# A change to a kernel

A Trainium2 kernel in Tile. Each change is traced through the code before it is run; then its result is given, and at the end why.

## The inputs

From the reference program:

~~~python
D_MODEL = 1024
BATCH = 1
SEQ = 1024
DEPTH = 2
CHUNK = 64
Q_BLOCK = 128
CONV_K = 4
EPS = 1e-6
GLA_HEADS = 4
GLA_DK = 64
GLA_DV = 128
GLA_QK = GLA_HEADS * GLA_DK
GLA_WIDTH = GLA_HEADS * GLA_DV
GLA_GATE_RANK = 16
GLA_GATE_TEMP = 16.0
DIFF_HEADS = 4
DIFF_DH = 64
DIFF_DV = 2 * DIFF_DH
DIFF_QK = DIFF_HEADS * 2 * DIFF_DH
DIFF_WIDTH = DIFF_HEADS * DIFF_DV
MIX_WIDTH = GLA_WIDTH + DIFF_WIDTH
GLA_CONV_WIDTH = 2 * GLA_QK + GLA_WIDTH
SPLIT_SIZES = (GLA_QK, GLA_QK, GLA_WIDTH, GLA_GATE_RANK, GLA_WIDTH,
               DIFF_QK, DIFF_QK, DIFF_WIDTH, DIFF_WIDTH)
IN_WIDTH = 2 * GLA_QK + 2 * GLA_WIDTH + GLA_GATE_RANK + 2 * DIFF_QK + 2 * DIFF_WIDTH
DEPTH_2 = 1
MLA_HEADS = 8
MLA_Q_LORA = 256
MLA_KV_LORA = 128
MLA_NOPE_DIM = 64
MLA_ROPE_DIM = 32
MLA_V_DIM = 64
ROPE_THETA = 10000.0
SC_DIM = 256
SC_WIDTH = 3
SSD_HEADS = 4
SSD_HEAD_DIM = 64
SSD_GROUPS = 2
SSD_STATE = 128
SSD_CONV_WIDTH = 4
SSD_CHUNK = 128
FFN_DIM = 2816
FFN_CONV_WIDTH = 3
NORM_EPS = 1e-6
def setup_inputs(seed=0):
    out = dict(first_inputs(seed))
    for name, value in second_inputs(seed + 1).items():
        if name != "x":
            out[name + "_2"] = value
    return out
def setup_inputs(seed=0):
    import zlib
    import numpy as np
    out = dict(_drawn_inputs(seed))
    spreads = {}
    factors = {'norm_g': 5.982,
     'b_gk': 8.0,
     'gla_norm_g': 8.0,
     'qn_g': 8.0,
     'kn_g': 8.0,
     'lam_q1': 5.635,
     'lam_k1': 4.347,
     'lam_q2': 4.485,
     'lam_k2': 5.793,
     'diff_norm_g': 8.0,
     'norm_mix_post_2': 28.408,
     'norm_ffn_pre_2': 20.184,
     'norm_ffn_post_2': 40.248,
     'mla_q_norm_2': 8.0,
     'mla_kv_norm_2': 8.0,
     'ssd_conv_b_2': 25.193,
     'ssd_d_2': 62.608,
     'ssd_norm_2': 37.64,
     'ffn_conv_b_2': 19.897,
     'ssd_dt_bias_2': 8.0,
     'ssd_a_log_2': 5.022}
    for name, (base, spread) in spreads.items():
        noise = np.random.default_rng([zlib.crc32(name.encode()), seed]).standard_normal(out[name].shape)
        drawn = base * np.exp(spread * noise) if base else spread * noise
        out[name] = __import__('jax').numpy.asarray(drawn.astype(out[name].dtype))
    for name, factor in factors.items():
        out[name] = (out[name] * factor).astype(out[name].dtype)
    return out
~~~

## The kernel

This version passes the check below. Parts that the changes do not touch are left out, as marked.

~~~python
import math
from contextlib import ExitStack
import numpy as np
import concourse.bass as bass
import concourse.tile as tile
from concourse import mybir
from concourse.masks import make_identity
F32 = mybir.dt.float32
F32R = mybir.dt.float32r
BF16 = mybir.dt.bfloat16
I32 = mybir.dt.int32
AF = mybir.ActivationFunctionType
ALU = mybir.AluOpType
AX = mybir.AxisListType
PSUM = bass.MemoryType.PSUM
DRAM = bass.MemoryType.DRAM
P = 128
D = 1024
S = 1024
KT = D // P
HALF = 512
NF = 22
WR = 2
EPS = 1e-6
NEG = -1.0e30
MAGIC = float(0x5F3759DF)
PI_SAFE = 3.1415925
def _vec_index():
    off, idx = 0, {}
    def put(name, n):
        nonlocal off
        idx[name] = off
        off += n
# ... lines 34 to 60 left out
VIDX, NVEC = _vec_index()
def build(ctx, tc, io, out, upto=99, dbg=None):
    nc = tc.nc
    V, A, T, G = nc.vector, nc.scalar, nc.tensor, nc.gpsimd
    const = ctx.enter_context(tc.tile_pool(name="const", bufs=1))
    wpool = ctx.enter_context(tc.tile_pool(name="wpool", bufs=2))
    small = ctx.enter_context(tc.tile_pool(name="small", bufs=4))
    dpool = ctx.enter_context(tc.tile_pool(name="dpool", bufs=1, space=DRAM))
    vec = const.tile([P, NVEC], F32, name="vec")
    nc.sync.dma_start(vec, io["vec"])
    def col(name, i=0, p0=0, p1=P):
        j = VIDX[name] + i
        return vec[p0:p1, j:j + 1]
    def col_block(name):
        return vec[:, VIDX[name]:VIDX[name] + KT]
    ident = const.tile([P, P], F32, name="ident")
    make_identity(nc, ident)
    n8 = const.tile([P, 1], F32, name="n8")
    G.memset(n8, -0.125)
    n96 = const.tile([P, 1], F32, name="n96")
    G.memset(n96, -(96.0 ** -0.5))
    ident_b = const.tile([P, P], BF16, name="ident_b")
    V.tensor_copy(ident_b, ident)
    ones_d = const.tile([P, P], F32, name="ones_d")
    G.memset(ones_d, 1.0 / D)
    ones_h = const.tile([P, P], F32, name="ones_h")
    G.memset(ones_h, 1.0 / 128)
    ones_q = const.tile([P, P], F32, name="ones_q")
    G.memset(ones_q, 1.0 / 256)
    bones = const.tile([P, P], F32, name="bones")
# ... lines 91 to 93 left out
    half_q = const.tile([1, P], BF16, name="half_q")
    G.memset(half_q, 0.0)
    G.memset(half_q[:, 0:64], 1.0)
    half_k = const.tile([1, P], BF16, name="half_k")
    G.memset(half_k, 0.0)
    G.memset(half_k[:, 64:128], NEG)
    tri = const.tile([P, P], BF16, name="tri")
    G.memset(tri, 0.0)
    G.affine_select(out=tri, in_=tri, compare_op=ALU.is_ge, fill=NEG, base=0, pattern=[[-1, P]], channel_multiplier=1)
    trit = const.tile([P, P], BF16, name="trit")
    G.memset(trit, 0.0)
    G.affine_select(out=trit, in_=trit, compare_op=ALU.is_ge, fill=NEG, base=0, pattern=[[1, P]], channel_multiplier=-1)
    def rows(shape=(P, S), dt=F32):
        return dpool.tile(list(shape), dt)
    def transpose(dst, src):
        n = src.shape[0]
        T.transpose(dst, src, ident[:n, :n])
    def load_w(src, kt, m=P, pool=None, tag="w", bufs=3):
        hi, lo = ((pool or wpool).tile([P, kt, m], F32R, tag=tag + e, name="w" + e, bufs=bufs) for e in "hl")
        n = kt * m
        fh, fl = (t.rearrange("p k m -> p (k m)") for t in (hi, lo))
        for a in range(0, n, HALF):
            b = min(n, a + HALF)
            raw = wpool.tile([P, HALF], F32, tag="wr", name="wr", bufs=WR)[:, :b - a]
            nc.sync.dma_start(raw, src[:, a:b])
            with tc.high_priority():
                A.activation(fh[:, a:b], raw, AF.Copy)
                V.tensor_tensor(fl[:, a:b], raw, fh[:, a:b].bitcast(F32), ALU.subtract)
        return hi, lo
    def mm3(ps, w, r, start, stop):
        (wh, wl), (rh, rl) = w, r
        T.matmul(ps, wh, rh, start=start, stop=False)
        T.matmul(ps, wh, rl, start=False, stop=False)
        T.matmul(ps, wl, rh, start=False, stop=stop)
    def split(hi, lo, src):
        A.activation(hi, src, AF.Copy)
        V.tensor_tensor(lo, src, hi.bitcast(F32), ALU.subtract)
    def rstd_y(pss, dsts, y):
        b = pss[0].shape[1] // 32
        n = b * len(pss)
        x, xh, t = (small.tile([P, 32], F32, tag=f"nw{i}", name=f"nw{i}", bufs=2)[:, :n] for i in range(3))
        for i, (ps, d) in enumerate(zip(pss, dsts)):
# ... lines 136 to 139 left out
        for _ in range(3):
# ... lines 141 to 143 left out
    def spread(dst, y):
        V.transpose(out=dst, in_=y.unsqueeze(2).to_broadcast([P, y.shape[1], 32]))
    def rstd(pss, dsts):
        b = pss[0].shape[1] // 32
        y = small.tile([P, 32], F32, tag="nw3", name="nw3", bufs=2)[:, :b * len(pss)]
        rstd_y(pss, dsts, y)
        for i, d in enumerate(dsts):
            spread(d, y[:, i * b:(i + 1) * b])
    def softmax_rows(bank, dst, nk, ncol, passes, mask, sums):
        scs = []
        mx = small.tile([P, 2], F32, tag="mx", name="mx")
        nb = small.tile([P, 1], F32, tag="nb", name="nb")
        for i, n0 in enumerate(range(0, nk, HALF)):
            n1 = min(nk, n0 + HALF)
            last = n1 == nk
            sc = bank()
            for e, (lw, r) in enumerate(passes):
                T.matmul(sc[:, :n1 - n0], lw, r[:, n0:n1], start=e == 0, stop=e == len(passes) - 1 and not last)
            if last:
                T.matmul(sc[:, n1 - n0 - P:n1 - n0], mask[0], mask[1], start=False, stop=True)
            V.reduce_max(mx[:, i:i + 1], sc[:, :n1 - n0], axis=AX.X)
            scs.append((sc, n0, n1))
        two = len(scs) == 2
        V.scalar_tensor_tensor(nb, mx[:, 0:1], mx[:, 1:2] if two else mx[:, 0:1], ncol[0], ALU.max, ALU.mult)
        for i, (sc, n0, n1) in enumerate(scs):
            A.activation(dst[:, n0:n1], sc[:, :n1 - n0], AF.Exp, bias=nb, scale=ncol[1], accum_out=sums[:, i:i + 1])
        if two:
            V.tensor_tensor(sums[:, 0:1], sums[:, 0:1], sums[:, 1:2], ALU.add)
    def silu2(t, z):
        A.activation(t, z, AF.Tanh, scale=0.5)
        V.scalar_tensor_tensor(z, t, 1.0, z, ALU.add, ALU.mult)
    def hsl(hf):
        return slice(hf * HALF, (hf + 1) * HALF)
    hpool = ExitStack()
    hp = hpool.enter_context(tc.tile_pool(name="H", bufs=1, side="right"))
    HT = [[hp.tile([P, KT, HALF], F32R, name=f"H{e}{hf}") for e in "hl"] for hf in range(2)]
    def hk(k, c0, c1):
        hf, o = divmod(c0, HALF)
        return tuple(t[:, k, o:o + c1 - c0] for t in HT[hf])
    def gemm_cols(ps, w, c0, c1, m=P):
        hi, lo = w
        for k in range(KT):
            mm3(ps, (hi[:, k, :m], lo[:, k, :m]), hk(k, c0, c1), k == 0, k == KT - 1)
# ... lines 187 to 189 left out
    def norm_split(t, xm, k, c0, c1, r, gcol, shift=None):
        V.scalar_tensor_tensor(t, xm, gcol(k), r, ALU.mult, ALU.mult)
        hi, lo = hk(k, c0, c1)
        if shift is None:
            split(hi, lo, t)
        else:
            A.activation(hi, t, AF.Identity, bias=shift(k))
            V.scalar_tensor_tensor(lo, t, shift(k), hi.bitcast(F32), ALU.add, ALU.subtract)
    mods = [[const.tile([P, KT], F32, name=f"mod{l}{p}") for p in range(3)] for l in range(2)]
    g1s = [const.tile([P, KT], F32, name=f"g1_{l}") for l in range(2)]
    PRE = (2, 4, 5)
    pre = {}
    pres = ExitStack()
    with ExitStack() as es:
        prep = pres.enter_context(tc.tile_pool(name="prep", bufs=1, space=PSUM, reuse_waits="tile"))
        pool = es.enter_context(tc.tile_pool(name="init", bufs=1))
        psp = es.enter_context(tc.tile_pool(name="initp", bufs=2, space=PSUM, reuse_waits="tile"))
        xt = [pool.tile([P, S], F32, name=f"x{k}") for k in range(KT)]
        crow = pool.tile([P, D], F32, name="crow")
# ... lines 209 to 212 left out
        ct = small.tile([P, KT], F32, tag="ct", name="ct")
        cact = small.tile([P, KT], F32, tag="ct", name="ct")
        A.activation(ct, cv, AF.Tanh, scale=0.5)
        V.scalar_tensor_tensor(ct, ct, 1.0, cv, ALU.add, ALU.mult)
        V.tensor_scalar(cact, ct, 0.5, None, ALU.mult)
        t = pool.tile([P, S], F32, tag="sq0", name="sq0", bufs=2)
        A.activation(t, crow, AF.Tanh, scale=0.5)
        V.scalar_tensor_tensor(crow, t, 1.0, crow, ALU.add, ALU.mult)
        for j in PRE:
            pre[j] = [prep.tile([P, HALF], F32, name=f"pre{j}{hf}") for hf in range(2)]
        pss = pre[PRE[-1]]
        for k in range(KT):
            t = pool.tile([P, S], F32, tag="sq0", name="sq0", bufs=2)
# ... lines 226 to 228 left out
        rs = [pool.tile([P, HALF], F32, name=f"rs{hf}") for hf in range(2)]
        rstd(pss, rs)
        wi = {}
        for k in range(KT):
            wt = pool.tile([P, D], F32, tag="adw", name="adw", bufs=4)
            nc.sync.dma_start(wt, io["w_scale0"][k])
            ac = small.tile([P, 1], F32, tag="ac", name="ac")
# ... lines 236 to 238 left out
            wt = pool.tile([P, KT, P], F32, tag="adw", name="adw", bufs=4)
            nc.sync.dma_start(wt, io["w_shift0"][k])
            ps = psp.tile([P, 1], F32, tag="ax", name="adaps")
# ... lines 242 to 247 left out
            for hf in range(2):
                t = pool.tile([P, HALF], F32, tag="nt", name="nt", bufs=2)
# ... lines 250 to 253 left out
    g.sel2 = const.tile([4, 2, P], F32, name="sel2")
    V.tensor_copy(g.sel2.rearrange("p g (j c) -> p (g j) c", c=64), ident[0:4, 0:4].unsqueeze(2).to_broadcast([4, 4, 64]))
    od = dpool.tile([KT, P, S], F32, name="od")
    mixers = ExitStack()
    L = mixers.enter_context(tc.tile_pool(name="L", bufs=1, reuse_waits="tile"))
    def wk(dt=F32, shape=(P, S)):
        return L.tile(list(shape), dt, tag="w", name="w", bufs=8)
    def sh(dt=F32, shape=(P, HALF)):
        return L.tile(list(shape), dt, tag="s", name="s", bufs=6)
    def big(tag, dt=F32, shape=(P, S)):
        return L.tile(list(shape), dt, tag=tag, name=tag, bufs={"p": 4, "ev": 2, "z": 2}.get(tag, 1))
    def long():
        return L.tile([P, HALF], F32, tag="acc", name="acc", bufs=2)
    preu = {}
    for j in PRE:
        preu[j] = wk()
        for hf in range(2):
            A.activation(preu[j][:, hsl(hf)], pre[j][hf], AF.Copy)
    pres.close()
    pm = mixers.enter_context(tc.tile_pool(name="pm", bufs=1, space=PSUM, reuse_waits="tile"))
    pc = mixers.enter_context(tc.tile_pool(name="pc", bufs=3, space=PSUM, reuse_waits="tile"))
    pt = mixers.enter_context(tc.tile_pool(name="pt", bufs=2, space=PSUM, reuse_waits="tile"))
    px = mixers.enter_context(tc.tile_pool(name="px", bufs=1, space=PSUM, reuse_waits="tile"))
    g.one_mm = False
    turns = {}
    def turn(name, n):
        turns[name] = (turns.get(name, -1) + 1) % n
        return turns[name]
    def mm_tile():
        return pm.tile([P, HALF], F32, tag="mb" if not g.one_mm and turn("mm", 2) else "ma", name="mm")
    def sc_tile():
        if g.one_mm and turn("sc", 4) == 3:
            return pm.tile([P, HALF], F32, tag="mb", name="sc")
        return pc.tile([P, HALF], F32, tag="sc", name="sc")
    def proj_steps(src, dst):
        w = load_w(src, KT)
        for hf in range(2):
            ps = mm_tile()
            gemm_cols(ps, w, hf * HALF, (hf + 1) * HALF)
            A.activation(dst[:, hsl(hf)], ps, AF.Copy)
            yield
    def proj(src, dst):
        for _ in proj_steps(src, dst):
            pass
    def tokens(dst, src, scale=1.0):
        for q in range(2):
            ps = pt.tile([P, 4, P], F32, tag="tp", name="tp")
            for i in range(4):
                transpose(ps[:, i, :], src[:, (4 * q + i) * P:(4 * q + i + 1) * P])
            A.activation(dst[:, 4 * q:4 * q + 4, :], ps, AF.Copy, scale=scale)
    def silu2(z):
        for hf in range(2):
            t, zh = sh(), z[:, hsl(hf)]
            A.activation(t, zh, AF.Tanh, scale=0.5)
            V.scalar_tensor_tensor(zh, t, 1.0, zh, ALU.add, ALU.mult)
    def group_rstd(src, ones, c0=0, c1=S):
        pss, rs = [], []
        for a in range(c0, c1, HALF):
            n = min(HALF, c1 - a)
            ps = pt.tile([P, HALF], F32, tag="tp", name="ms")[:, :n]
# ... lines 314 to 322 left out
    def headnorm(o, ones, gcol, z, dst, c0=0, c1=S, direct=False):
        rs = group_rstd([o], ones, c0, c1)
        for i, r in enumerate(rs):
            a = c0 + i * HALF
            b = a + r.shape[1]
            V.scalar_tensor_tensor(r, o[:, a:b], gcol, r, ALU.mult, ALU.mult)
            V.tensor_tensor(r, r, z[:, a:b], ALU.mult)
            if direct:
                split(*hk(dst, a, b), r)
            else:
                nc.sync.dma_start(od[dst][:, a:b], r)
    def load_o(k, c0, c1):
        raw = sh()[:, :c1 - c0]
        nc.sync.dma_start(raw, od[k][:, c0:c1])
        split(*hk(k, c0, c1), raw)
    def sumsq(acc, src, first):
        if first:
            A.activation(acc, src, AF.Square)
        else:
            t = sh()[:, :acc.shape[1]]
            A.activation(t, src, AF.Square)
            V.tensor_tensor(acc, acc, t, ALU.add)
    def col_mean(acc):
        ps = px.tile([P, HALF], F32, tag="ax", name="nps")[:, :acc.shape[1]]
        T.matmul(ps, ones_d, acc, start=True, stop=True)
        return ps
    def slabs(tiles, n):
        return [t[:, a:a + n] for t in tiles for a in range(0, S, n)][:KT]
# ... lines 351 to 354 left out
    def ada_later():
        if not later:
            return
        l, part, k = later.pop(0)
        ac = small.tile([P, 2], F32, tag="ac2", name="ac")
        for i in range(2):
            wt = sh()
            nc.sync.dma_start(wt, io["w_ada1"][3 * l + part - 2, k, i])
            V.scalar_tensor_tensor(wt, wt, 0.5, cact2[:, hsl(i)], ALU.mult, ALU.mult, accum_out=ac[:, i:i + 1])
        b = VIDX[f"b_ada{l}"] + part * KT + k
        V.scalar_tensor_tensor(mods[l][part][:, k:k + 1], ac[:, 0:1], vec[:, b:b + 1], ac[:, 1:2], ALU.add, ALU.add)
    def layer(l, xsrc, xdst):
        lam_init = 0.8 - 0.6 * math.exp(-0.3 * l)
        win = io["w_in"][l]
        def conv_silu(j, ci):
            u = preu.pop(j, None) if l == 0 else None
            if u is None:
                u = big("p")
                proj(win[j], u)
            acc = wk()
            cw = lambda tap: col(f"conv{l}", tap * 8 + ci)
            A.activation(acc, u, AF.Copy, scale=cw(3))
            for s in (1, 2, 3):
                V.scalar_tensor_tensor(acc[:, s:], u[:, :S - s], cw(3 - s), acc[:, s:], ALU.mult, ALU.add)
            silu2(acc)
            return acc
        lv = VIDX[f"lam{l}"]
        lp = small.tile([64, 2], F32, tag="lp", name="lp")
        V.tensor_tensor(lp[:, 0:1], vec[0:64, lv:lv + 1], vec[0:64, lv + 1:lv + 2], ALU.mult)
        V.tensor_tensor(lp[:, 1:2], vec[0:64, lv + 2:lv + 3], vec[0:64, lv + 3:lv + 4], ALU.mult)
        lps = px.tile([P, 2], F32, tag="ax", name="ax")
        T.matmul(lps, ones_d[0:64], lp, start=True, stop=True)
        le = small.tile([P, 2], F32, tag="le", name="le")
        A.activation(le, lps, AF.Exp, scale=float(D))
        nlam = const.tile([P, 1], F32, name=f"nlam{l}")
        V.scalar_tensor_tensor(nlam, le[:, 1:2], -lam_init, le[:, 0:1], ALU.add, ALU.subtract)
        dg = const.tile([P, 1], F32, name=f"dg{l}")
        V.tensor_scalar(dg, col(f"diff_g{l}"), 0.5 * (1.0 - lam_init), None, ALU.mult)
        gg = const.tile([P, 1], F32, name=f"gg{l}")
        V.tensor_scalar(gg, col(f"gla_g{l}"), 0.5, None, ALU.mult)
        graw = wpool.tile([P, KT, 16], F32, tag="wr", name="wr", bufs=WR)
        nc.sync.dma_start(graw, io["w_glr"][l].rearrange("p (k m) -> p k m", k=KT))
        gw = wpool.tile([P, KT, 32], F32R, tag="gw", name="gw", bufs=1)
# ... lines 398 to 400 left out
        for hf in range(2):
# ... lines 402 to 408 left out
        GQ, GK, GV, GZ, DQ, DK, DV, DZ = 0, 2, 4, 8, 12, 16, 20, 24
        def gla_pair(p):
            mn = wk()
            ab = wk()
            for hf in range(2):
                ps = px.tile([P, HALF], F32, tag="ax", name="ax")
# ... lines 415 to 426 left out
            a = L.tile([P, 16], F32, tag="ga", name="ga", bufs=2)
# ... lines 428 to 442 left out
            for t in range(8):
                for c in range(2):
                    n = 2 * t + c
                    rs = slice(64 * c, 64 * c + 64)
                    ups = px.tile([P, 2, P], F32, tag="ax", name="ax")
# ... lines 448 to 450 left out
                    for j in range(2):
                        hs = slice(64 * j, 64 * j + 64)
                        if n == 0:
                            V.tensor_copy(cur[hs], ups[hs, j, :])
                        else:
                            V.scalar_tensor_tensor(cur[hs], prev[hs], a[hs, n:n + 1], ups[hs, j, :], ALU.mult, ALU.add)
                    prev = cur
            qc = conv_silu(GQ + p, p)
            os_ = [wk(), wk()]
            for qt in range(4):
                qb = big(("ah", "al")[qt % 2], F32, (P, 4, 2, 64))
                G.memset(qb[0:64, :, 1, :], 0.0)
                G.memset(qb[64:128, :, 0, :], 0.0)
                for j in range(2):
                    hs = slice(64 * j, 64 * j + 64)
                    A.activation(qb[hs, :, j, :], qc[hs, qt * 256:(qt + 1) * 256].rearrange("p (c t) -> p c t", t=64), AF.Copy, scale=0.0625)
                ops = px.tile([P, 4, 2, 64], F32, tag="ax", name="ax")
                for c in range(4):
# ... lines 469 to 478 left out
        def diff_prep(h):
            res = Ns()
            def qk(j, gname):
                u = big("ev")
                proj(win[j + h], u)
                for i, r in enumerate(group_rstd([u], bones)):
                    V.scalar_tensor_tensor(u[:, hsl(i)], u[:, hsl(i)], col(gname), r, ALU.mult, ALU.mult)
                return u
            k = qk(DK, f"kn{l}")
            res.kh = [wk(F32R), wk(F32R)]
            res.kl = wk(F32R)
            for m in range(2):
                a, b = slice(64 * m, 64 * m + 64), slice(64 - 64 * m, 128 - 64 * m)
                A.activation(res.kh[m][a], k[a], AF.Copy)
                V.tensor_tensor(res.kl[a], k[a], res.kh[m][a].bitcast(F32), ALU.subtract)
                nc.gpsimd.dma_start(res.kh[m][b], res.kh[m][a])
            q = qk(DQ, f"qn{l}")
            res.q = [wk(F32R), wk(F32R)]
            for m in range(2):
                a, b = slice(64 * m, 64 * m + 64), slice(64 - 64 * m, 128 - 64 * m)
                A.activation(res.q[m][a], q[a], AF.Copy)
                V.tensor_tensor(res.q[m][b], q[a], res.q[m][a].bitcast(F32), ALU.subtract)
            v = big("ev")
            proj(win[DV + h], v)
            res.vh = big("vh", F32R, (P, 8, P))
            res.vl = big("vl", F32R, (P, 8, P))
            for qd in range(2):
                ps = pt.tile([P, 4, P], F32, tag="tp", name="tp")
                for i in range(4):
                    transpose(ps[:, i, :], v[:, (4 * qd + i) * P:(4 * qd + i + 1) * P])
                split(res.vh[:, 4 * qd:4 * qd + 4, :], res.vl[:, 4 * qd:4 * qd + 4, :], ps)
            return res
        def diff_attn(r, o, sb):
            attn = []
            for i in (2 * sb, 2 * sb + 1):
                nk = (i + 1) * P
                ls = small.tile([P, 2, 2], F32, tag="ls", name="ls")
                ps_ = []
                for m in range(2):
                    p = big("p")
                    a = slice(64 * m, 64 * m + 64)
                    lw = r.q[m][:, i * P:(i + 1) * P]
                    softmax_rows(sc_tile, p, nk, (n8, 0.125), ((lw, r.kh[m]), (lw[a], r.kl[a])), (half_q, half_k), ls[:, m])
                    ps_.append(p)
                rl = small.tile([P, 1], F32, tag="rl", name="rl")
                cf = small.tile([P, 1], F32, tag="cf", name="cf")
                V.reciprocal(rl, ls[:, 0, 0:1])
                V.reciprocal(cf, ls[:, 1, 0:1])
                V.scalar_tensor_tensor(cf, cf, nlam, ls[:, 0, 0:1], ALU.mult, ALU.mult)
                V.scalar_tensor_tensor(ps_[0][:, :nk], ps_[1][:, :nk], cf, ps_[0][:, :nk], ALU.mult, ALU.add)
                attn.append((ps_[0], rl))
            pv, rows = weights_rows(attn, P)
            def mm(kb, c0, ah, al, start, stop):
                mm3(pv[:, c0:], (r.vh[:, kb, :], r.vl[:, kb, :]), (ah, al), start, stop)
            weighted(attn, sb, mm)
            ob = o[:, sb * 256:(sb + 1) * 256]
            A.activation(ob, pv, AF.Copy)
            V.tensor_tensor(ob, rows, ob, ALU.mult)
            ada_later()
            ada_later()
        def out_part(c0, c1, xs):
            n = c1 - c0
            gate = mods[l][2]
            acc = long()[:, :n]
            for m in range(KT):
                w = load_w(io["w_out"][l, m], KT)
                xo = L.tile([P, HALF], F32, tag="xo", name="xo", bufs=2)[:, :n]
                nc.sync.dma_start(xo, xsrc[m][:, c0:c1])
                ps = mm_tile()[:, :n]
                gemm_cols(ps, w, c0, c1)
                V.scalar_tensor_tensor(xs[m], ps, gate[:, m:m + 1], xo, ALU.mult, ALU.add)
                nc.sync.dma_start(xdst[m][:, c0:c1], xs[m])
                sumsq(acc, xs[m], m == 0)
            r = long()[:, :n]
            rstd([col_mean(acc)], [r])
            for k in range(KT):
                if l == 0:
                    norm_split(sh()[:, :n], xs[k], k, c0, c1, r, lambda k: g1s[1][:, k:k + 1], lambda k: mods[1][0][:, k:k + 1])
                else:
                    norm_split(sh()[:, :n], xs[k], k, c0, c1, r, lambda k: col("mix_pre", k))
# ... lines 559 to 576 left out
        def operand(c0, c1):
            for k in range(7):
                load_o(k, c0, c1)
            headnorm(o, ones_h, dg, z, 7, c0, c1, True)
# ... lines 581 to 585 left out
        out_part(HALF, S, slabs([wk() for _ in range(4)], HALF))
    def weights_rows(attn, m):
        ps = px.tile([P, HALF], F32, tag="ax", name="ax")
        for e, (_, rl) in enumerate(attn):
            T.matmul(ps[:m, 256 + e * P:256 + (e + 1) * P], rl.to_broadcast([P, m]), ident, start=True, stop=True)
        return ps[:, :256], ps[:m, 256:]
    def weighted(attn, sb, mm):
        nkb = 2 * sb + 2
        for k0 in range(0, nkb, 4):
            k1 = min(nkb, k0 + 4)
            ah = big("ah", F32R, (P, 4, 256))
            al = big("al", F32R, (P, 4, 256))
            for e in range(2):
                ke = min(k1, 2 * sb + e + 1)
                n = ke - k0
                if n <= 0:
                    continue
                tp = pt.tile([P, 4, P], F32, tag="tp", name="tp")
                for kb in range(k0, ke):
                    transpose(tp[:, kb - k0, :], attn[e][0][:, kb * P:(kb + 1) * P])
                split(ah[:, :n, e * P:(e + 1) * P], al[:, :n, e * P:(e + 1) * P], tp[:, :n, :])
            for kb in range(k0, k1):
                c0 = P if kb == 2 * sb + 1 else 0
                mm(kb, c0, ah[:, kb - k0, c0:], al[:, kb - k0, c0:], kb == 0, kb == nkb - 1)
    xd = dpool.tile([KT, P, S], F32, name="xd0")
    xd1 = dpool.tile([KT, P, S], F32, name="xd1")
    xd2 = dpool.tile([KT, P, S], F32, name="xd2")
    yff = [const.tile([P, 16], F32, name=f"yff{i}") for i in range(2)]
    layer(0, io["xT"], xd)
    layer(1, xd, xd1)
    def mix():
        SSD, SC, CQ, CKV, KR = 0, 8, 14, 16, 17
        win = io["w_in2"]
        qd = dpool.tile([8, 96, S], F32, name="qd")
        kd = dpool.tile([8, 64, S], F32, name="kd")
        krd = dpool.tile([32, S], F32, name="krd")
        vd = dpool.tile([8, P, 8, 64], F32, name="vd")
        kr = big("vl")
        proj(win[KR], kr)
        cos, sin = big("ah"), big("al")
        c1 = float(np.float32(6.28125))
# ... lines 627 to 629 left out
        for hf in range(2):
            pi_, ang, kq = sh(I32), sh(), sh()
            nc.sync.dma_start(pi_, io["pos"][0:1, hsl(hf)].to_broadcast([P, HALF]))
            V.tensor_copy(ang, pi_)
            V.tensor_scalar(ang, ang, col("inv_freq"), None, ALU.mult)
            V.tensor_scalar(kq, ang, 1.0 / (2.0 * math.pi), 12582912.0, ALU.mult, ALU.add)
            V.tensor_scalar(kq, kq, -12582912.0, None, ALU.add)
            for cc in (c1, c2, c3):
                V.scalar_tensor_tensor(ang, kq, -cc, ang, ALU.mult, ALU.add)
            V.tensor_scalar(ang, ang, PI_SAFE, -PI_SAFE, ALU.min, ALU.max)
            A.activation(sin[:, hsl(hf)], ang, AF.Sin, scale=col("rope_sign"))
            A.activation(ang, ang, AF.Abs)
            V.tensor_scalar(ang, ang, -1.0, math.pi / 2, ALU.mult, ALU.add)
            A.activation(cos[:, hsl(hf)], ang, AF.Sin)
        def latent(j, n, ones, gname):
            us = []
            for i in range(n):
                u = big("ev")
                proj(win[j + i], u)
                us.append(u)
            res = [(wk(F32R), wk(F32R)) for _ in us]
            for hf, r in enumerate(group_rstd(us, ones)):
                for i, u in enumerate(us):
                    uh = u[:, hsl(hf)]
                    V.scalar_tensor_tensor(uh, uh, col(gname, i), r, ALU.mult, ALU.mult)
                    split(res[i][0][:, hsl(hf)], res[i][1][:, hsl(hf)], uh)
            return res
        def up(ps, w, lat, hf):
            for k, (hi, lo) in enumerate(lat):
                mm3(ps, (w[0][:, k, :], w[1][:, k, :]), (hi[:, hsl(hf)], lo[:, hsl(hf)]), k == 0, k == len(lat) - 1)
        ckv = latent(CKV, 1, ones_h, "kv_norm")
        cq = latent(CQ, 2, ones_q, "q_norm")
        for hf in range(2):
            t, u = sh(), sh()
            V.tensor_tensor(t[64:96], kr[64:96, hsl(hf)], cos[64:96, hsl(hf)], ALU.mult)
            V.tensor_tensor(u[64:96], kr[96:128, hsl(hf)], sin[96:128, hsl(hf)], ALU.mult)
            V.tensor_tensor(t[64:96], t[64:96], u[64:96], ALU.add)
            nc.sync.dma_start(krd[:, hsl(hf)], t[64:96])
        for p in range(4):
            for src, lat, dst in (("w_kv_k", ckv, kd), ("w_q_up", cq, qd)):
                w = load_w(io[src][p], len(lat))
                for hf in range(2):
                    ps, t = mm_tile(), sh()
# ... lines 673 to 684 left out
        for quad in range(2):
            wa, wb = load_w(io["w_q_up"][4 + quad], 2), load_w(io["w_q_up"][6 + quad], 2)
            for hf in range(2):
                pa, pb, t, u = mm_tile(), mm_tile(), sh(), sh()
                up(pa, wa, cq, hf)
                up(pb, wb, cq, hf)
                V.tensor_tensor(t, pa, cos[:, hsl(hf)], ALU.mult)
                V.tensor_tensor(u, pb, sin[:, hsl(hf)], ALU.mult)
                V.tensor_tensor(t, t, u, ALU.add)
                nc.sync.dma_start(qd[4 * quad:4 * quad + 4, 64:96, hsl(hf)], t)
        dt, ab, u1 = (big("p", F32, (4, S)) for _ in range(3))
        dtb = col("dt_bias", 0, 0, 4)
        A.activation(ab, kr[0:4], AF.Abs, bias=dtb)
        A.activation(ab, ab, AF.Exp, scale=-1.0)
        V.tensor_scalar(u1, ab, 1.0, None, ALU.add)
        V.scalar_tensor_tensor(ab, u1, -1.0, ab, ALU.add, ALU.subtract, reverse1=True)
# ... lines 701 to 704 left out
        ea = small.tile([4, 1], F32, tag="ea", name="ea")
# ... lines 706 to 712 left out
        dps = pt.tile([P, 2, 8, 4], F32, tag="tp", name="dps")
# ... lines 714 to 716 left out
        dtc, nacs, aend, wend, dec = (L.tile([P, 8, 4], F32, name=f"dt{i}") for i in range(5))
        V.tensor_copy(dtc, dps[:, 0])
        V.tensor_scalar(nacs, dps[:, 1], -1.0, None, ALU.mult)
        def acs_rows(ps, h, hf, mask):
            T.matmul(ps, ident[0:4, h:h + 1].to_broadcast([4, P]), acs[:, hsl(hf)], start=True, stop=not mask)
            if mask:
                T.matmul(ps, ident_b, trit.unsqueeze(1).to_broadcast([P, 4, P]), start=False, stop=True)
        def conv_silu(ci):
            u = big("ev")
            proj(win[SSD + 2 + ci], u)
            acc = wk()
            cw = lambda tap: col("ssd_conv", tap * 6 + ci)
            A.activation(acc, u, AF.Identity, scale=cw(3), bias=col("ssd_conv_b", ci))
            for s_ in (1, 2, 3):
                V.scalar_tensor_tensor(acc[:, s_:], u[:, :S - s_], cw(3 - s_), acc[:, s_:], ALU.mult, ALU.add)
            for hf in range(2):
                t, ah = sh(), acc[:, hsl(hf)]
                A.activation(t, ah, AF.Tanh, scale=0.5)
                V.tensor_scalar(t, t, 0.5, 0.5, ALU.mult, ALU.add)
                V.tensor_tensor(ah, ah, t, ALU.mult)
            return acc
# ... lines 738 to 740 left out
        for gi in range(2):
# ... lines 742 to 749 left out
            for j in range(2):
                h = 2 * gi + j
                dc = wk(shape=(P, 8, P))
                for hf in range(2):
                    ps = px.tile([P, 4, P], F32, tag="ax", name="ax")
                    acs_rows(ps, h, hf, False)
                    V.tensor_copy(aend[:, 4 * hf:4 * hf + 4, h], ps[:, :, P - 1])
                    ps2 = px.tile([P, 4, P], F32, tag="ax", name="ax")
# ... lines 758 to 771 left out
            for c in range(7):
                st = px.tile([P, P], F32, tag="ax", name="ax")
# ... lines 774 to 780 left out
            E = big("p")
            for hf in range(2):
                ps = px.tile([P, HALF], F32, tag="ax", name="ax")
# ... lines 784 to 786 left out
            for hf in range(2):
                yo = pt.tile([P, 4, P], F32, tag="tp", name="yo")
# ... lines 789 to 799 left out
                yd = pc.tile([P, 4, P], F32, tag="sc", name="yd")
                for c in range(4):
                    cc = 4 * hf + c
                    gp = px.tile([P, P], F32, tag="ax", name="ax")
# ... lines 804 to 815 left out
        for hf, r in enumerate(group_rstd(ys, ones_q)):
# ... lines 817 to 838 left out
        scale = 96.0 ** -0.5
# ... lines 840 to 858 left out
        def mla(r, o, sb):
            (qh, ql), (kh, kl) = r.q, r.k
            attn = []
            for i in (2 * sb, 2 * sb + 1):
# ... lines 863 to 865 left out
                ls2 = small.tile([P, 2], F32, tag="l1", name="l1")
                softmax_rows(sc_tile, p, nk, (n96, scale), ((qh[:, qs], kh), (qh[:, qs], kl), (ql[:, qs], kh)), (ident_b, tri), ls2)
                rl = small.tile([P, 1], F32, tag="rl", name="rl")
                V.reciprocal(rl, ls2[:, 0:1])
                attn.append((p, rl))
            pv, rows = weights_rows(attn, 64)
            def mm(kb, c0, ah, al, start, stop):
                T.matmul(pv[:, c0:], r.v[:, kb, :], ah, start=start, stop=False)
                T.matmul(pv[:, c0:], r.v[:, kb, :], al, start=False, stop=stop)
# ... lines 875 to 879 left out
        def out_part(c0, c1, xs):
            hf, n = c0 // HALF, HALF
            acc = long()
            for m in range(KT):
# ... lines 884 to 886 left out
                A.activation(xs[m], ps, AF.Copy)
                sumsq(acc, xs[m], m == 0)
                yield
            r = long()
            rstd([col_mean(acc)], [r])
            acc = long()
            for m in range(KT):
                xo = L.tile([P, HALF], F32, tag="xo", name="xo", bufs=2)
                nc.sync.dma_start(xo, xd1[m][:, c0:c1])
                V.scalar_tensor_tensor(xs[m], xs[m], col("mix_post", m), r, ALU.mult, ALU.mult)
                V.tensor_tensor(xs[m], xs[m], xo, ALU.add)
                hi, lo = hk(m, c0, c1)
                A.activation(hi, xs[m], AF.Copy, scale=col("ffn_pre", m))
                V.scalar_tensor_tensor(lo, xs[m], col("ffn_pre", m), hi.bitcast(F32), ALU.mult, ALU.subtract)
                nc.sync.dma_start(xd2[m][:, c0:c1], xs[m])
                sumsq(acc, xs[m], m == 0)
            rstd_y([col_mean(acc)], [sh()], yff[hf])
        def operand(c0, c1, o):
            for k in (0, 1, 2, 4, 5, 6, 7):
                load_o(k, c0, c1)
            split(*hk(3, c0, c1), o[:, c0:c1])
        def take(steps, n=1):
            for _ in range(n):
                next(steps, None)
# ... lines 911 to 923 left out
        for sb in (0, 1):
# ... lines 925 to 927 left out
        for sb in (2, 3):
# ... lines 929 to 936 left out
    with ExitStack() as es:
        L = es.enter_context(tc.tile_pool(name="F", bufs=1, reuse_waits="tile"))
        pm = es.enter_context(tc.tile_pool(name="Fpm", bufs=4, space=PSUM, reuse_waits="tile"))
        pd = es.enter_context(tc.tile_pool(name="Fpd", bufs=3, space=PSUM, reuse_waits="tile"))
        px = es.enter_context(tc.tile_pool(name="Fpx", bufs=1, space=PSUM, reuse_waits="tile"))
        def u_tile():
            return L.tile([P, S], F32, tag="ev", name="ev", bufs=4)
        FIRST = (0, NF, 1, NF + 1)
        pre2 = {j: u_tile() for j in FIRST}
        ws = {j: load_w(io["w_up"][j], KT) if i < 3 else load_w(io["w_up"][j], KT, P, L, "d", 2) for i, j in enumerate(FIRST)}
        rff = L.tile([P, S], F32, name="rff")
        ya = [L.tile([P, S], F32, name=f"x{k}") for k in range(KT)]
        for hf in range(2):
            spread(rff[:, hsl(hf)], yff[hf])
        def up_half(w, u, hf):
            ps = pm.tile([P, HALF], F32, tag="mm", name="mm")
            gemm_cols(ps, w, hf * HALF, (hf + 1) * HALF)
            V.tensor_tensor(u[:, hsl(hf)], ps, rff[:, hsl(hf)], ALU.mult)
        def conv(j, u, c0, c1):
            acc = L.tile([P, S], F32, tag="cv", name="cv", bufs=3)[:, :c1 - c0]
            cw = lambda tap: col("ffn_conv", tap * 2 * NF + j)
            A.activation(acc, u[:, c0:c1], AF.Identity, scale=cw(2), bias=col("ffn_conv_b", j))
            for s_ in (1, 2):
                o = s_ if c0 == 0 else 0
                V.scalar_tensor_tensor(acc[:, o:], u[:, c0 + o - s_:c1 - s_], cw(2 - s_), acc[:, o:], ALU.mult, ALU.add)
            return acc
        def g_tiles():
            return L.tile([P, S], F32R, tag="gh", name="gh", bufs=3), L.tile([P, S], F32R, tag="gl", name="gl", bufs=3)
        def gated(f, ug, uu, gh, gl, c0, c1):
            ga = conv(f, ug, c0, c1)
            ua = conv(NF + f, uu, c0, c1)
            A.activation(ga, ga, AF.Silu)
            V.tensor_tensor(ga, ga, ua, ALU.mult)
            split(gh[:, c0:c1], gl[:, c0:c1], ga)
        def load_d(f):
            return load_w(io["w_down"][f], 1, D, L, "d", 2)
        def down(gs, m, c0, c1, first):
            n = c1 - c0
            ps = pd.tile([P, HALF], F32, tag="dn", name="dn")[:, :n]
            for i, (gh, gl, w) in enumerate(gs):
                ms = slice(m * P, (m + 1) * P)
                mm3(ps, (w[0][:, 0, ms], w[1][:, 0, ms]), (gh[:, c0:c1], gl[:, c0:c1]), i == 0, i == 1)
            y = ya[m][:, c0:c1]
            if first:
                V.tensor_copy(y, ps)
            else:
                V.tensor_tensor(y, ps, y, ALU.add)
        for hf in range(2):
            for j in FIRST:
                up_half(ws[j], pre2[j], hf)
        def up_tile(j):
            u = pre2.pop(j, None)
            if u is None:
                w = load_w(io["w_up"][j], KT)
                u = u_tile()
                for hf in range(2):
                    up_half(w, u, hf)
            return u
# ... lines 995 to 1006 left out
        last = (NF - 2, NF - 1)
# ... lines 1008 to 1010 left out
        xo = {}
        def ups(hf):
            for i, f in enumerate(last):
                for j in (f, NF + f):
                    up_half(load_w(io["w_up"][j], KT), us[j], hf)
                gated(f, us[f], us[NF + f], gs[i][0], gs[i][1], hf * HALF, (hf + 1) * HALF)
        def downs(c0, c1, on_pe):
            n = c1 - c0
            ps = px.tile([P, HALF], F32, tag="ax", name="nps")[:, :n]
            if not on_pe:
                acc = L.tile([P, S], F32, tag="cv", name="acc", bufs=3)[:, :n]
# ... lines 1022 to 1033 left out
        def scale_of(ps):
            r = L.tile([P, S], F32, tag="cv", name="rstd", bufs=3)[:, :ps.shape[1]]
            rstd([ps], [r])
            return r
        def finish(c0, c1, r):
            for m in range(KT):
                y = ya[m][:, c0:c1]
                V.scalar_tensor_tensor(y, y, col("ffn_post", m), r, ALU.mult, ALU.mult)
                V.tensor_tensor(y, y, xo[m, c0 // HALF][:, c0 % HALF:c0 % HALF + c1 - c0], ALU.add)
                nc.sync.dma_start(out[m][:, c0:c1], y)
        ups(0)
        gs = [gs[i] + (load_d(f),) for i, f in enumerate(last)]
        ps = downs(0, HALF, False)
# ... lines 1047 to 1049 left out
        xp = es.enter_context(tc.tile_pool(name="X", bufs=1, side="right", reuse_waits="tile"))
        for h in range(2):
            xt = xp.tile([P, KT, HALF], F32, name=f"xo{h}")
# ... lines 1053 to 1055 left out
        ps = downs(HALF, HALF + 256, False)
# ... lines 1057 to 1065 left out
def _cols(w, cols, kt):
    m = w[:, cols]
    return np.ascontiguousarray(m.reshape(kt, P, -1).transpose(1, 0, 2).reshape(P, -1))
def _chan(v):
    return np.asarray(v).reshape(-1, P).T
def _rep(v):
    v = np.asarray(v).reshape(-1)
    return np.tile(v, P // v.size)[:, None]
def _pad(v, p0=0):
    r = np.zeros((P, 1), np.float32)
    v = np.asarray(v).reshape(-1)
    r[p0:p0 + v.size, 0] = v
    return r
# ... lines 1079 to 1082 left out
    def put(name, arr):
        vec[:, VIDX[name]:VIDX[name] + arr.shape[1]] = arr
# ... lines 1085 to 1113 left out
    kr = np.zeros((D, P), np.float32)
# ... lines 1115 to 1147 left out
def kernel(**inputs):
    import concourse.bacc as bacc
    from concourse.bass_utils import run_bass_kernel_spmd
    arrays = {f"in_{k}_dram": v for k, v in layout(inputs).items()}
    nc = bacc.Bacc("TRN2", target_bir_lowering=False, num_devices=1)
    io = {k[3:-5]: nc.dram_tensor(k, v.shape, mybir.dt.from_np(v.dtype), kind="ExternalInput").ap() for k, v in arrays.items()}
    out = nc.dram_tensor("out_0_dram", (KT, P, S), F32, kind="ExternalOutput").ap()
    with tile.TileContext(nc) as tc, ExitStack() as ctx:
        build(ctx, tc, io, out)
    r = run_bass_kernel_spmd(nc, [arrays], core_ids=[0])
    return np.ascontiguousarray(np.asarray(r.results[0]["out_0_dram"]).reshape(D, S).T).reshape(1, S, D)
~~~

## The check

Each version is built for the chip and then run in the instruction-level simulator with its race detector on. The run must end, and the outputs must be finite and agree with the reference within bounds. A version can fail by a data race, a semaphore race, a deadlock, NaN or inf, wrong values, a read of memory that it has not written, or a refusal by the build. The simulator fills memory that was never written with NaN and refuses most reads of bytes that still belong to an earlier tile. Tile gives a tile its slot at its first write; tiles of one tag take their slots in the order in which the code first writes them, while other ready work may be reordered; a deadlock over slots is found when the kernel is built.

## Change 1, to the kernel above

~~~diff
--- before.py
+++ after.py
@@ -91,12 +91,9 @@
     G.memset(bones, 0.0)
     G.memset(bones[0:64, 0:64], 1.0 / 64)
     G.memset(bones[64:128, 64:128], 1.0 / 64)
-    half_q = const.tile([1, P], BF16, name="half_q")
-    G.memset(half_q, 0.0)
-    G.memset(half_q[:, 0:64], 1.0)
-    half_k = const.tile([1, P], BF16, name="half_k")
-    G.memset(half_k, 0.0)
-    G.memset(half_k[:, 64:128], NEG)
+    half = const.tile([P, P], BF16, name="half")
+    G.memset(half, 0.0)
+    G.memset(half[0:64, 64:128], NEG)
     tri = const.tile([P, P], BF16, name="tri")
     G.memset(tri, 0.0)
     G.affine_select(out=tri, in_=tri, compare_op=ALU.is_ge, fill=NEG, base=0, pattern=[[-1, P]], channel_multiplier=1)
@@ -261,7 +258,7 @@
     def sh(dt=F32, shape=(P, HALF)):
         return L.tile(list(shape), dt, tag="s", name="s", bufs=6)
     def big(tag, dt=F32, shape=(P, S)):
-        return L.tile(list(shape), dt, tag=tag, name=tag, bufs={"p": 4, "ev": 2, "z": 2}.get(tag, 1))
+        return L.tile(list(shape), dt, tag=tag, name=tag, bufs={"p": 4, "ev": 2, "z": 2, "ah": 2, "al": 2}.get(tag, 1))
     def long():
         return L.tile([P, HALF], F32, tag="acc", name="acc", bufs=2)
     preu = {}
@@ -458,7 +455,7 @@
             qc = conv_silu(GQ + p, p)
             os_ = [wk(), wk()]
             for qt in range(4):
-                qb = big(("ah", "al")[qt % 2], F32, (P, 4, 2, 64))
+                qb = big("ah", F32, (P, 4, 2, 64))
                 G.memset(qb[0:64, :, 1, :], 0.0)
                 G.memset(qb[64:128, :, 0, :], 0.0)
                 for j in range(2):
@@ -485,19 +482,22 @@
                     V.scalar_tensor_tensor(u[:, hsl(i)], u[:, hsl(i)], col(gname), r, ALU.mult, ALU.mult)
                 return u
             k = qk(DK, f"kn{l}")
-            res.kh = [wk(F32R), wk(F32R)]
-            res.kl = wk(F32R)
+            res.k, res.q = [], []
             for m in range(2):
+                t = wk(F32R)
                 a, b = slice(64 * m, 64 * m + 64), slice(64 - 64 * m, 128 - 64 * m)
-                A.activation(res.kh[m][a], k[a], AF.Copy)
-                V.tensor_tensor(res.kl[a], k[a], res.kh[m][a].bitcast(F32), ALU.subtract)
-                nc.gpsimd.dma_start(res.kh[m][b], res.kh[m][a])
+                A.activation(t[a], k[a], AF.Copy)
+                V.tensor_tensor(t[b], k[a], t[a].bitcast(F32), ALU.subtract)
+                res.k.append(t)
             q = qk(DQ, f"qn{l}")
-            res.q = [wk(F32R), wk(F32R)]
             for m in range(2):
+                hi, lo = wk(F32R), wk(F32R)
                 a, b = slice(64 * m, 64 * m + 64), slice(64 - 64 * m, 128 - 64 * m)
-                A.activation(res.q[m][a], q[a], AF.Copy)
-                V.tensor_tensor(res.q[m][b], q[a], res.q[m][a].bitcast(F32), ALU.subtract)
+                A.activation(hi[a], q[a], AF.Copy)
+                nc.gpsimd.dma_start(hi[b], hi[a])
+                G.memset(lo[b], 0.0)
+                V.tensor_tensor(lo[a], q[a], hi[a].bitcast(F32), ALU.subtract)
+                res.q.append((hi, lo))
             v = big("ev")
             proj(win[DV + h], v)
             res.vh = big("vh", F32R, (P, 8, P))
@@ -516,9 +516,7 @@
                 ps_ = []
                 for m in range(2):
                     p = big("p")
-                    a = slice(64 * m, 64 * m + 64)
-                    lw = r.q[m][:, i * P:(i + 1) * P]
-                    softmax_rows(sc_tile, p, nk, (n8, 0.125), ((lw, r.kh[m]), (lw[a], r.kl[a])), (half_q, half_k), ls[:, m])
+                    softmax_rows(sc_tile, p, nk, (n8, 0.125), [(t[:, i * P:(i + 1) * P], r.k[m]) for t in r.q[m]], (ident_b, half), ls[:, m])
                     ps_.append(p)
                 rl = small.tile([P, 1], F32, tag="rl", name="rl")
                 cf = small.tile([P, 1], F32, tag="cf", name="cf")
@@ -590,23 +588,21 @@
             T.matmul(ps[:m, 256 + e * P:256 + (e + 1) * P], rl.to_broadcast([P, m]), ident, start=True, stop=True)
         return ps[:, :256], ps[:m, 256:]
     def weighted(attn, sb, mm):
-        nkb = 2 * sb + 2
-        for k0 in range(0, nkb, 4):
-            k1 = min(nkb, k0 + 4)
-            ah = big("ah", F32R, (P, 4, 256))
-            al = big("al", F32R, (P, 4, 256))
-            for e in range(2):
-                ke = min(k1, 2 * sb + e + 1)
-                n = ke - k0
-                if n <= 0:
-                    continue
-                tp = pt.tile([P, 4, P], F32, tag="tp", name="tp")
-                for kb in range(k0, ke):
-                    transpose(tp[:, kb - k0, :], attn[e][0][:, kb * P:(kb + 1) * P])
-                split(ah[:, :n, e * P:(e + 1) * P], al[:, :n, e * P:(e + 1) * P], tp[:, :n, :])
-            for kb in range(k0, k1):
-                c0 = P if kb == 2 * sb + 1 else 0
-                mm(kb, c0, ah[:, kb - k0, c0:], al[:, kb - k0, c0:], kb == 0, kb == nkb - 1)
+        last = 2 * sb
+        for k0 in range(0, last + 2, 2):
+            ah = big("ah", F32R, (P, 4, P))
+            al = big("al", F32R, (P, 4, P))
+            tp = pt.tile([P, 4, P], F32, tag="tp", name="tp")
+            for kb in range(2):
+                for e in range(2):
+                    if k0 < last or e >= kb:
+                        transpose(tp[:, 2 * kb + e, :], attn[e][0][:, (k0 + kb) * P:(k0 + kb + 1) * P])
+            for c0, c1 in ((0, 4),) if k0 < last else ((0, 2), (3, 4)):
+                split(ah[:, c0:c1], al[:, c0:c1], tp[:, c0:c1])
+            for kb in range(2):
+                c0 = P if k0 == last and kb else 0
+                h, lo = (t.rearrange("p c q -> p (c q)")[:, 256 * kb + c0:256 * kb + 256] for t in (ah, al))
+                mm(k0 + kb, c0, h, lo, k0 + kb == 0, k0 + kb == last + 1)
     xd = dpool.tile([KT, P, S], F32, name="xd0")
     xd1 = dpool.tile([KT, P, S], F32, name="xd1")
     xd2 = dpool.tile([KT, P, S], F32, name="xd2")
@@ -622,7 +618,7 @@
         vd = dpool.tile([8, P, 8, 64], F32, name="vd")
         kr = big("vl")
         proj(win[KR], kr)
-        cos, sin = big("ah"), big("al")
+        cos, sin = ([big(t, F32, (P, HALF)) for _ in range(2)] for t in ("ah", "al"))
         c1 = float(np.float32(6.28125))
         c2 = float(np.float32(2.0 * math.pi - c1))
         c2 = float(np.float32(int(c2 * 2**22) / 2**22))
@@ -637,10 +633,10 @@
             for cc in (c1, c2, c3):
                 V.scalar_tensor_tensor(ang, kq, -cc, ang, ALU.mult, ALU.add)
             V.tensor_scalar(ang, ang, PI_SAFE, -PI_SAFE, ALU.min, ALU.max)
-            A.activation(sin[:, hsl(hf)], ang, AF.Sin, scale=col("rope_sign"))
+            A.activation(sin[hf], ang, AF.Sin, scale=col("rope_sign"))
             A.activation(ang, ang, AF.Abs)
             V.tensor_scalar(ang, ang, -1.0, math.pi / 2, ALU.mult, ALU.add)
-            A.activation(cos[:, hsl(hf)], ang, AF.Sin)
+            A.activation(cos[hf], ang, AF.Sin)
         def latent(j, n, ones, gname):
             us = []
             for i in range(n):
@@ -661,8 +657,8 @@
         cq = latent(CQ, 2, ones_q, "q_norm")
         for hf in range(2):
             t, u = sh(), sh()
-            V.tensor_tensor(t[64:96], kr[64:96, hsl(hf)], cos[64:96, hsl(hf)], ALU.mult)
-            V.tensor_tensor(u[64:96], kr[96:128, hsl(hf)], sin[96:128, hsl(hf)], ALU.mult)
+            V.tensor_tensor(t[64:96], kr[64:96, hsl(hf)], cos[hf][64:96], ALU.mult)
+            V.tensor_tensor(u[64:96], kr[96:128, hsl(hf)], sin[hf][96:128], ALU.mult)
             V.tensor_tensor(t[64:96], t[64:96], u[64:96], ALU.add)
             nc.sync.dma_start(krd[:, hsl(hf)], t[64:96])
         for p in range(4):
@@ -688,8 +684,8 @@
                 pa, pb, t, u = mm_tile(), mm_tile(), sh(), sh()
                 up(pa, wa, cq, hf)
                 up(pb, wb, cq, hf)
-                V.tensor_tensor(t, pa, cos[:, hsl(hf)], ALU.mult)
-                V.tensor_tensor(u, pb, sin[:, hsl(hf)], ALU.mult)
+                V.tensor_tensor(t, pa, cos[hf], ALU.mult)
+                V.tensor_tensor(u, pb, sin[hf], ALU.mult)
                 V.tensor_tensor(t, t, u, ALU.add)
                 nc.sync.dma_start(qd[4 * quad:4 * quad + 4, 64:96, hsl(hf)], t)
         dt, ab, u1 = (big("p", F32, (4, S)) for _ in range(3))
~~~

### Trace

1. The hunks, in order.
 - Mask constants: `half_q` and `half_k`, each `[1, P]`, become one `half` `[P, P]` BF16 in `const`.
 - `big`: tags "ah" and "al" go from 1 slot to 2.
 - `gla_pair`: `qb` uses only tag "ah".
 - `diff_prep`: `res.kh`, `res.kl` and `res.q` (five `wk` tiles) become `res.k` (two) and `res.q` (two pairs). An SBUF copy by DMA moves from k to q, and a `G.memset` on `lo[b]` is added.
 - `diff_attn`: the passes and mask arguments of `softmax_rows`.
 - `weighted`: chunks of two key blocks; `ah`/`al` become `(P, 4, P)`; new indices in `tp`.
 - `mix`: `cos` and `sin` become lists of two `[P, HALF]` tiles, with four use sites.

2. Mask. `T.matmul(sc[...], mask[0], mask[1], start=False, stop=True)` formerly gave half_q[q]·half_k[k], which is NEG where q < 64 and k ≥ 64. Now the stationary operand is `ident_b`, so the product is `half` itself, with `half[0:64, 64:128]` = NEG, row q and column k. The regions are identical. Off-diagonal terms are 0 times -1e30, which is a finite zero. All 128 rows of `half` are cleared by `G.memset(half, 0.0)` before the partial memset, and `ident_b` is written from `ident` in the setup. A matmul computes lhsT.T @ rhs (the Trainium skill, TensorE), and both operands are BF16 with K = 128. Do `half_q` or `half_k` survive in a printed line? Their only printed reader was the replaced argument.

3. Space. The old "ah" maximum was `(P, 4, 256)` or `(P, S)` in F32, 4096 bytes × 1. The printed users now are `qb` (4·2·64·4 = 2048), `weighted` (4·128·4 = 2048) and `cos` (512·4 = 2048), two slots each, so 4096 again; "al" matches. `const` loses one small row. The printed lines show no growth. A left-out user of these tags in short_conv or the SSD part would alter the maximum, and that is not visible.

4. `qb`. For qt = 0..3 the tiles take "ah" slots 0, 1, 0, 1, where they formerly alternated ah, al, ah, al. The two memsets and the two activations still fill both halves. At qt = 2 the slot waits for the readers of qt = 0, which precede it in program order. No later tile is needed to release an earlier one.

5. Key operand. For m = 0, a = 0:64 and b = 64:128. `A.activation(t[a], k[a], AF.Copy)` puts k_hi in a, and `V.tensor_tensor(t[b], k[a], t[a].bitcast(F32), ALU.subtract)` puts k_lo in b. For m = 1 the halves swap. Every partition of `t` is written. Both vector inputs start at the same partition, so the hang condition for inputs in different quadrants does not arise. Writing from partitions a to b is the form the old code used for `res.q`.

6. Query operand. `hi[a]` is q_hi, and the DMA copies it to `hi[b]`. `lo[a]` is q_lo, and `G.memset(lo[b], 0.0)` fills the rest. Does the pair of passes give the same score?
 - Pass 0: hi·t = q_hi·k_hi + q_hi·k_lo.
 - Pass 1: lo·t = q_lo·k_hi + 0·k_lo.
 - The old sum: q_hi·k_hi + q_lo·k_hi from the full pass, plus q_hi·k_lo from the half pass.

 The three terms agree. k_lo is finite, so the zero half adds no NaN. The DMA reads `hi[a]` after the activation and Tile orders that; the DMA is same-dtype on GpSimd, as the removed copy of `kh` was.

7. Is `G.memset` on an F32R tile legal? The target is SBUF, a 64-partition slice starting at 0 or 64, and a 4-byte element. GpSimd is barred from PSUM. The Trainium skill does not say anything about the F32R label for memset. Zero has an exact value in any rounding. No printed line settles the builder's view, so a small risk remains open.

8. `softmax_rows` with the new list. `passes` has two entries, each `(t[:, i*P:(i+1)*P], r.k[m])`, giving [128,128] against `r[:, n0:n1]` of at most 512 columns. For i = 0, nk = 128: one chunk, start at e = 0, the last pass with stop False, and the mask at columns 0:128 with stop True. For i = 7, nk = 1024: the first chunk stops at e = 1, and the second ends with the mask at 384:512. The group opens and closes once per bank.

9. `weighted`, sb = 0. last = 0 and k0 = 0 only. The transposes fill slots 0 and 1 (kb = 0, e = 0 and 1) and slot 3 (kb = 1, e = 1); `e >= kb` skips slot 2. The splits are (0,2) and (3,4), so slot 2 of `tp`, `ah` and `al` is neither written nor read. `mm(0, 0, cols 0:256, start)`, then c0 = 128 and cols 384:512, which is slot 3, with stop.

10. `weighted`, middle and last trips. At sb = 1, k0 = 0 is below last = 2: four transposes, one split (0,4), then two 256-column products at 0:256 and 256:512. For k0 = 2 the shape of step 9 returns. At sb = 3, k0 = 0, 2, 4 are full; k0 = 6 uses blocks 6 and 7. Row tile e = 0 has (6+1)·128 valid columns, so block 6 is valid and block 7 is skipped. Start falls only on block 0 and stop only on block 7. Slot 2kb+e flattened equals 256kb + 128e, matching query columns e·128.

11. Does the start clear spoil `rows` in the same bank? `first_mm` clears bits, not data, over the bank (the Trainium skill, PSUM). The `rows` groups are complete single matmuls issued before, so their data stay. `pv` block 0 covers all 256 columns, so later blocks accumulate on written bits, including the c0 = 128 tail.

12. Rope. `sin[hf]` and `cos[hf]` are each fully written `[P, HALF]` before use. First writes in each tag come in list order, and two tiles occupy two slots. `cos[hf][64:96]` and `sin[hf][96:128]` match the old slices, and the quad loop uses the whole tile. No printed line still indexes `cos[:, ...]`.

13. Slots of tag "w", 8 of them. Old live set in a diff head: 5. New: 2 + 4 = 6. If `o` is also `wk`, the total is 7, which still fits one head; the next head's prep follows release. The question is the earlier call of layer's out_part, in the lines left out just before `out_part(HALF, S, slabs([wk() for _ in range(4)], HALF))`. If it takes two `wk` tiles while `r` and `o` still live for sb = 2 and 3, then 9 exceed 8 and a deadlock follows; if it takes "ev", nothing changes. The printed final call comes after the attention, when the six are dead. The deciding lines are left out, so no fault can be established here.

14. Weighing. The arithmetic, masking, slot indices and rope halves all agree with the former version. The riskiest new access is reading `lo` over all 128 partitions, closed by `G.memset(lo[b], 0.0)` together with the subtraction into `lo[a]`. The residual risks are a slot deadlock from the sixth `wk` tile and, lower, the F32R memset. The forecast is a pass.

Verdict before the run: it passes the check (chance of passing: 71 in 100).

### Result

The version was refused by the build.

~~~text
AssertionError: memset: ap has dtype dt.float32r, which MEMSET cannot write (the compiler back end fails NEFF generation with NCC_IXCG864, an ISA check); memset a float32 bitcast of the access pattern instead, ap.bitcast(dt.float32), which fills it with the constant's float32 bits (a float32r matmul truncates the low 12 mantissa bits of whatever the tile holds)
  line 1152, in kernel: build(ctx, tc, io, out)
  line 610, in build: layer(0, io["xT"], xd)
  line 560, in layer: r = diff_prep(h)
  line 498, in diff_prep: G.memset(lo[b], 0.0)
~~~

## Trying a fix

Step 7 raised this very point and left it open as a small risk. The message settles it: `hi, lo = wk(F32R), wk(F32R)` makes `lo` a float32r tile, and `G.memset(lo[b], 0.0)`, line 498, writes it with MEMSET, which cannot. The fill needs a float32 view.

~~~diff
--- before.py
+++ after.py
@@ -496,5 +496,5 @@
                 A.activation(hi[a], q[a], AF.Copy)
                 nc.gpsimd.dma_start(hi[b], hi[a])
-                G.memset(lo[b], 0.0)
+                G.memset(lo[b].bitcast(F32), 0.0)
                 V.tensor_tensor(lo[a], q[a], hi[a].bitcast(F32), ALU.subtract)
                 res.q.append((hi, lo))
~~~

The bitcast names the same bytes as F32, and the float32 bits of 0.0 are all zero, so truncation of the low bits changes nothing. Every other printed memset writes an F32 or BF16 tile. The remaining risk is the sixth `wk` tile of a head: eight slots of tag "w" may run out where the left-out lines before the last `out_part` take more of them, which would show as a deadlock. That weighs moderately. Chance of passing: 73 in 100.

The patched version passed the check.

The patch cures the fault. The run confirms that the build accepts the float32 view and that the outputs stay within bounds; the patched version was not run on a chip. The slot shortage that the forecast feared, a guess at left-out lines, did not show. The patch gives up no part of the change and adds no order, and no other printed memset needs mending. The change's other hunks passed together, none tested alone.

## Why change 1 failed

An instruction's output dtype has to be one that it can write. For MEMSET this excludes float32r, a rule that the build's message supplies as an ISA check, applied while the kernel is traced. Before the change, the printed memsets filled only F32 or BF16 tiles, and the F32R tiles in `diff_prep` were filled by `A.activation`, `V.tensor_tensor` and a DMA.

On a chip. The build refuses this version, so no program exists and nothing reaches a chip.

The trace in hindsight. Step 7 asked the right question, "Is `G.memset` on an F32R tile legal?", and then weighed things that do not decide it: the partition slice, the element size, the PSUM bar and the exactness of zero. Step 14 then ranked it below the slot suspicion and cited the refused line itself as what closes the riskiest access.

The printed code held a warning. Every printed memset before the change has an F32 or BF16 target, `qb` is declared F32, and F32R halves are read on the vector engine through `.bitcast(F32)`. A memset on F32R was thus, among the printed lines, a new pairing of instruction and dtype.

The arithmetic of steps 2 and 6, the slot indices of steps 9 and 10 and the count of six in step 13 hold on recount. The patched version keeps all six `wk` tiles and passed, so the deadlock that step 13 feared does not arise.

To carry over. When a change adds a memset on a tile declared float32r, check that MEMSET may write that dtype, and not only the engine, memory and value; the message allows the fill through a float32 bitcast.
